# A change to a kernel

A Trainium2 kernel in Tile. Each change is traced through the code before it is run; then its result is given, and at the end why.

## The inputs

From the reference program:

~~~python
D_MODEL = 1024
BATCH = 1
SEQ = 256
DEPTH = 2
N_MIXERS = 4
RMS_EPS = 1e-6
LN_EPS = 1e-5
NEG_INF = -1e30
BIG = 1e9
D_FF = -(-8 * D_MODEL // (3 * 256)) * 256
CONV_WIDTH = 31
NSA_HEAD_DIM = 64
NSA_HEADS = D_MODEL // NSA_HEAD_DIM
NSA_KV_GROUPS = 4
NSA_CMP_BLOCK = 32
NSA_CMP_STRIDE = 16
NSA_SLC_BLOCK = 64
NSA_TOP_N = 16
NSA_LOCAL_BLOCKS = 2
NSA_WINDOW = 512
NSA_Q_CHUNK = 32
NSA_PROJ = NSA_HEADS * NSA_HEAD_DIM + 6 * NSA_KV_GROUPS * NSA_HEAD_DIM + 3 * NSA_HEADS
ROPE_THETA = 500000.0
ROPE_DIMS = NSA_HEAD_DIM // 4
S5_GROUP = 16
S5_STATE = 64
S5_N_GROUPS = D_MODEL // S5_GROUP
POOL_WINDOWS = (2, 4, 8, 16)
POOL_GROUP = D_MODEL // len(POOL_WINDOWS)
N_A_LAYERS = DEPTH // 2
N_B_LAYERS = DEPTH - N_A_LAYERS
N_META = 16
EPS = 1e-6
NEG_INF_2 = -1e30
D_FF_2 = 2816
GLA_HEADS = 4
GLA_DK = D_MODEL // 2 // GLA_HEADS
GLA_DV = D_MODEL // GLA_HEADS
GLA_QK = GLA_HEADS * GLA_DK
GLA_V = GLA_HEADS * GLA_DV
GLA_RANK = 16
GLA_TAU = 16.0
CHUNK = 64
N_Q_HEADS = 16
def setup_inputs(seed=0):
    out = dict(first_inputs(seed))
    for name, value in second_inputs(seed + 1).items():
        if name != "x":
            out[name + "_2"] = value
    return out
def setup_inputs(seed=0):
    import zlib
    import numpy as np
    out = dict(_drawn_inputs(seed))
    spreads = {}
    factors = {'nsa_q_gain': 8.0,
     'nsa_k_gain': 8.0,
     'nsa_cmp_pos': 6.304,
     'nsa_cmp_b1': 5.514,
     'gla_norm_2': 14.813,
     'kv_norm_2': 14.544,
     'swa_sinks_2': 48.154}
    for name, (base, spread) in spreads.items():
        noise = np.random.default_rng([zlib.crc32(name.encode()), seed]).standard_normal(out[name].shape)
        drawn = base * np.exp(spread * noise) if base else spread * noise
        out[name] = __import__('jax').numpy.asarray(drawn.astype(out[name].dtype))
    for name, factor in factors.items():
        out[name] = (out[name] * factor).astype(out[name].dtype)
    return out
~~~

## The kernel

This version passes the check below. Parts that the changes do not touch are left out, as marked.

~~~python
import math
from contextlib import ExitStack, contextmanager, nullcontext
import numpy as np
import concourse.bacc as _bacc
import concourse.bass as bass
import concourse.tile as tile
from concourse import mybir
F32 = mybir.dt.float32
F32R = mybir.dt.float32r
BF16 = mybir.dt.bfloat16
I32 = mybir.dt.int32
AF = mybir.ActivationFunctionType
ALU = mybir.AluOpType
AX = mybir.AxisListType
PSUM = bass.MemoryType.PSUM
P = 128
D = 1024
KD = D // P
SEQ = 256
NM = 16
L2 = SEQ + NM
FF = 2816
MF = FF // P
UW = 2048
CW = 31
EPS = 1e-6
LN_EPS = 1e-5
NEG = -1e30
def fm_units(w, order=None):
    k, m = w.shape
    t = w.reshape(k // P, P, m // P, P)
    if order is not None:
        t = t[:, :, order]
    t = t.transpose(2, 0, 1, 3).reshape(-1, UW // P, P, P)
    return np.ascontiguousarray(t.transpose(0, 2, 1, 3).reshape(-1, P, UW))
def tm_units(w):
    k, m = w.shape
    t = w.reshape(k // 512, 4, P, m // 512, 512).transpose(3, 0, 2, 1, 4)
    return np.ascontiguousarray(t.reshape(-1, P, UW))
def pairs(n):
    return [i // 2 + (i % 2) * (n // 2) for i in range(n)]
def cols(v):
    v = np.asarray(v)
    return np.moveaxis(v.reshape(v.shape[:-1] + (v.shape[-1] // P, P)), -1, 0)
# ... lines 45 to 103 left out
def shape_consts():
# ... lines 105 to 114 left out
    half = 8
    inv = (500000.0 ** (-np.arange(half) / half)).astype(f)
    from fractions import Fraction
    pi = Fraction(31415926535897932384626433832795028841971693993751, 10 ** 49)
# ... lines 119 to 124 left out
    tab = np.concatenate([inv, np.array(parts)]).astype(f)
# ... lines 126 to 132 left out
    o["rep"] = np.tile(np.eye(16, dtype=f), (1, 4))
    o["trig"] = np.ascontiguousarray(np.broadcast_to(tab, (P, 16)))
    return o
TAPS = {
# ... lines 137 to 145 left out
BANKS = dict.fromkeys("abcd", 2)
COMMON = ("fg", "fs", "fu", "sq", "sqacc", "rv", "ry", "rq", "r", "rr", "rtok", "pv", "tl")
class Pre:
    def __init__(self, b, src, gi, T, cols=None):
        self.b, self.src, self.gi, self.T, self.cols = b, src, gi, T, cols
        self.hi, self.lo, self.acc, self.k = [], [], None, 0
# ... lines 152 to 162 left out
        sq = b.small("sq", bufs=3)[:, :T]
# ... lines 164 to 173 left out
    def all(self):
        for _ in range(KD):
            self.feed()
        return self
NSA_FILL = {-1: 28, 0: 20, 1: 16, 2: 16, 3: 16, 4: 8, 5: 8, 6: 8, 7: 8, 8: 8, 9: 8}
SWA_FILL = {-1: 24, 0: 8, 1: 8, 2: 9}
SWA_Q1 = 5
NDUM = 20
NWARM = 28
class B:
    def __init__(self, tc, nc, a, ctx):
        self.tc, self.nc, self.a = tc, nc, a
        pool = lambda **k: ctx.enter_context(tc.tile_pool(**k))
# ... lines 187 to 197 left out
    def name(self, s):
        self.n += 1
        return f"{s}_{self.n}"
    def t(self, pool, shape, dt=F32, tag=None, **k):
        return pool.tile(shape, dt, tag=tag, name=self.name(tag), **k)
    def small(self, tag, n=L2, dt=F32, **k):
        return self.t(self.sp if tag in COMMON else self.ph, [P, n], dt, tag, **k)
    def big(self, *shape, tag="big", dt=F32, parts=P):
        return self.t(self.bp, [P] + list(shape), dt, tag, bufs=self.nbig[tag])[:parts]
    @contextmanager
    def phase(self, name, psum, **nbig):
        with ExitStack() as ctx:
            pool = lambda **k: ctx.enter_context(self.tc.tile_pool(reuse_waits="tile", **k))
            self.nps, self.nbig = psum, nbig
            self.nth = {}
            self.bp = pool(name=name + "_big", bufs=1)
            self.ph = pool(name=name + "_ph", bufs=2)
            yield
    def ps(self, use="pm"):
        n = self.nth.get(use, 0)
        self.nth[use] = n + 1
        groups = self.nps[use]
        tag = groups[n % len(groups)]
        return self.t(self.pp, [P, 512], F32, "ps" + tag, bufs=BANKS[tag])
    def after(self, i):
        return nullcontext() if i is None else self.tc.issue_after(i.ins)
    def pe(self, fn, *a, **k):
        with self.after(self.pe_last if self.pin else None):
            i = fn(*a, **k)
        if self.pin:
            self.pe_last = i
        return i
    def mm(self, *a, **k):
        return self.pe(self.nc.tensor.matmul, *a, **k)
    @contextmanager
    def pinned(self):
        self.pin, self.pe_last = True, None
        yield
        self.pin = False
# ... lines 237 to 260 left out
        self.mhalf = self.t(c, [P, 16], tag="mhalf")
# ... lines 262 to 314 left out
    def raw(self, pieces):
        raw = self.t(self.wp, [P, UW], F32, "raw")
        w = UW // pieces
        for i in range(pieces):
            self.nc.sync.dma_start(raw[:, i * w:(i + 1) * w], self.a["wall"][self.nu][:, i * w:(i + 1) * w])
        self.nu += 1
        return raw
    def wtile(self):
        if self.cur is None or self.cur[2] == UW // P:
            hi, lo = self.unit()
            self.cur = [hi, lo, 0]
        i = self.cur[2]
        self.cur[2] += 1
        return self.cur[0][:, i * P:(i + 1) * P], self.cur[1][:, i * P:(i + 1) * P]
    def linear(self, nm, nk, T, xhi, xlo, evac):
        nc = self.nc
        for m in range(nm):
            ps = self.ps()
            for k in range(nk):
                hi, lo = self.wtile()
                nc.tensor.matmul(ps[:, :T], lhsT=hi, rhs=xhi[k], start=(k == 0), stop=False)
                nc.tensor.matmul(ps[:, :T], lhsT=hi, rhs=xlo[k], start=False, stop=False)
                nc.tensor.matmul(ps[:, :T], lhsT=lo, rhs=xhi[k], start=False, stop=(k == nk - 1))
            evac(m, ps[:, :T])
    def split(self, hi, lo, src):
        i = self.nc.scalar.activation(hi, src, AF.Copy)
        return i, self.nc.vector.tensor_sub(lo, src, hi.bitcast(F32))
# ... lines 342 to 355 left out
        ps = self.ps("aux")[:, :T]
        nc.tensor.matmul(ps, lhsT=self.mean, rhs=acc, start=True, stop=False)
        self.last_mean = nc.tensor.matmul(ps, lhsT=self.mean, rhs=s, start=False, stop=True)
        return ps
    def keep_clock(self, n, after=None):
        ps = self.ps("aux")
        with self.after(after):
            for i in range(n):
                self.nc.tensor.matmul(ps[:, :2 * P], lhsT=self.idle[:, :P], rhs=self.idle, start=(i == 0), stop=(i == n - 1))
    def table(self, after, fn=AF.Abs_reciprocal_sqrt):
        t = self.small("tl", 1)
        return self.nc.scalar.activation(t, after[:, :1], fn)
    def rsqrt(self, ps, T, eps, tag="r", half=1.0):
        nc = self.nc
        y = self.small("ry")[:, :T]
        nc.scalar.activation(y, ps, AF.Abs_reciprocal_sqrt, bias=eps, scale=1.0)
        v = self.small("rv")[:, :T]
        e = EPS if eps is self.eps else LN_EPS
        nc.scalar.activation(v, ps, AF.Copy, bias=-0.5 * half * e, scale=-0.5 * half)
# ... lines 375 to 379 left out
        return r
    def pow_rsqrt(self, out, src, n, scale):
        nc = self.nc
        v = self.small("pv", 16)[:, :n]
        nc.vector.tensor_scalar(v, src, scale, EPS, op0=ALU.mult, op1=ALU.add)
        nc.gpsimd.tensor_tensor(out=out, in0=v, in1=self.mhalf[:, :n], op=ALU.pow)
    def residual(self, src, T, pre):
        nc = self.nc
        def done(m, ps):
            nc.vector.tensor_add(src[m], src[m], ps)
            pre.feed()
        return done
# ... lines 392 to 417 left out
    def ffn(self, pre, done):
        nc = self.nc
        T = pre.T
# ... lines 421 to 424 left out
        def evac(m, ps):
            i, s = divmod(m, 2)
            if s == 0:
                g = self.small("fg", bufs=2)[:, :T]
                nc.vector.tensor_mul(g, ps, r)
                st["s"] = self.small("fs", bufs=2)[:, :T]
                nc.scalar.activation(st["s"], g, AF.Silu)
                nc.gpsimd.tensor_mul(st["s"], st["s"], r)
                return
            if i % 4 == 0:
                big[:] = [self.big(4, L2, dt=F32R) for _ in range(2)]
            u = self.small("fu", bufs=2)[:, :T]
            nc.vector.tensor_mul(u, ps, st["s"])
            hi, lo = big[0][:, i % 4, :T], big[1][:, i % 4, :T]
            self.split(hi, lo, u)
            hhi.append(hi)
            hlo.append(lo)
        self.linear(2 * MF, KD, T, pre.hi, pre.lo, evac)
        self.linear(KD, MF, T, hhi, hlo, done)
    def conv(self, src, done):
        nc = self.nc
        T = SEQ
        H = CW - 1
# ... lines 448 to 474 left out
        self.late_consts()
        def taps_dve(c, j0, j1, bias):
            u = us[c]
            acc = self.big(T, tag="cy")
            if bias:
                nc.vector.tensor_scalar(acc, u[:, j0:j0 + T], wd[:, c, j0:j0 + 1], cc[:, 2, c:c + 1],
                                        op0=ALU.mult, op1=ALU.add)
            else:
                nc.vector.tensor_scalar(acc, u[:, j0:j0 + T], wd[:, c, j0:j0 + 1], None, op0=ALU.mult)
            for j in range(j0 + 1, j1):
                nc.vector.scalar_tensor_tensor(acc, u[:, j:j + T], wd[:, c, j:j + 1], acc, op0=ALU.mult, op1=ALU.add)
            return acc
        def taps_pool(c, j0, j1, bias):
            u = us[c]
            acc = self.big(T, tag="cy")
            if bias:
                nc.scalar.activation(acc, u[:, j0:j0 + T], AF.Identity, bias=cc[:, 2, c:c + 1], scale=wd[:, c, j0:j0 + 1])
            else:
                nc.scalar.activation(acc, u[:, j0:j0 + T], AF.Copy, scale=wd[:, c, j0:j0 + 1])
            for j in range(j0 + 1, j1):
                pr = self.big(T, tag="pr")
                nc.scalar.activation(pr, u[:, j:j + T], AF.Copy, scale=wd[:, c, j:j + 1])
                nc.gpsimd.tensor_add(acc, acc, pr)
            return acc
        def taps_pe(c, j0, j1, bias):
            ps = self.ps("tap")[:, :T]
            for j in range(j0, j1):
                nc.tensor.matmul(ps, lhsT=diag[c, j], rhs=us[c][:, j:j + T], start=(j == j0), stop=(j == j1 - 1))
            o = self.big(T, tag="cy")
            if bias:
                nc.scalar.activation(o, ps, AF.Identity, bias=cc[:, 2, c:c + 1], scale=1.0)
            else:
                nc.vector.tensor_copy(o, ps)
            return o
# ... lines 509 to 511 left out
        def taps(c, engines):
            for i, (e, j0, j1) in enumerate(TAPS[c]):
                if e in engines:
                    parts[c, i] = fn[e](c, j0, j1, i == 0)
        def evac(m, ps):
            c, s = divmod(m, 2)
            if s == 0:
                a = self.small("fu", bufs=2)[:, :T]
                nc.vector.tensor_mul(a, ps, r)
                st["a"] = a
                return
            g = self.small("fg", bufs=2)[:, :T]
            nc.vector.tensor_mul(g, ps, r)
            sg = self.small("fs", bufs=2)[:, :T]
            i = nc.scalar.activation(sg, g, AF.Sigmoid, bias=cc[:, 1, c:c + 1], scale=1.0)
            u = self.big(H + T, tag="u")
            nc.gpsimd.memset(u[:, :H], 0.0)
            nc.vector.scalar_tensor_tensor(u[:, H:], st["a"], cc[:, 0, c:c + 1], sg, op0=ALU.add, op1=ALU.mult)
            us.append(u)
            taps(c, ("dve", "pool"))
            if c == 0:
                return
            with self.after(i):
                for cj in todo[:-(-len(todo) // (KD - c))]:
                    dg = self.big(P, tag="dg")
                    nc.scalar.activation(dg, self.ident, AF.Copy, scale=wd[:, cj[0], cj[1]:cj[1] + 1])
                    diag[cj] = dg
                    todo.remove(cj)
# ... lines 540 to 562 left out
        for k in range(KD):
            nc.vector.tensor_sub(y[k], y[k], mu)
            sq = self.small("sq", bufs=3)[:, :T]
            nc.scalar.activation(sq, y[k], AF.Square)
            nc.tensor.matmul(var, lhsT=self.mean, rhs=sq, start=(k == 0), stop=(k == KD - 1))
        rs = self.rsqrt(var, T, self.lneps, tag="r")
        self.table(rs, AF.Silu)
        his, los = [], []
        for k in range(KD):
            z = self.small("fg", bufs=2)[:, :T]
            nc.vector.tensor_mul(z, y[k], rs)
            s = self.small("fs", bufs=2)[:, :T]
            nc.scalar.activation(s, z, AF.Silu, bias=cc[:, 4, k:k + 1], scale=cc[:, 3, k:k + 1])
            hi, lo = self.big(T, tag="chi", dt=F32R), self.big(T, tag="clo", dt=F32R)
            i = self.split(hi, lo, s)
# ... lines 578 to 582 left out
    def trig_tables(self):
        nc = self.nc
        v = nc.vector
        MG = float(1.5 * 2 ** 23)
# ... lines 587 to 590 left out
        a3 = ang.rearrange("p (t f) -> p t f", t=2)
        v.tensor_tensor(out=a3, in0=pf.unsqueeze(2).to_broadcast([P, 2, 8]),
                        in1=self.trig[:, None, :8].to_broadcast([P, 2, 8]), op=ALU.mult)
        pb = self.small("tpb", 2 * n, BF16, bufs=1)
        pp = self.small("tpp", 3 * n, bufs=1)
# ... lines 596 to 604 left out
        for c in range(8):
            v.tensor_scalar(x[:, c * 3 * n:(c + 1) * 3 * n], pp, self.trig[:, 8 + c:9 + c], None, op0=ALU.mult)
        def frac(o, i):
            y = self.small("ty", 8 * 3 * n, bufs=1)[:, :i.shape[1]]
            v.tensor_scalar(y, i, MG, None, op0=ALU.add)
            v.tensor_scalar(y, y, -MG, None, op0=ALU.add)
            v.tensor_sub(o, i, y)
        frac(x, x)
        tot = self.small("ttot", n, bufs=1)
        v.tensor_reduce(tot, x.rearrange("p (c n) -> p n c", n=n), axis=AX.X, op=ALU.add)
        two = self.small("ttwo", 2 * n, bufs=1)
        v.tensor_copy(two[:, n:], tot)
        v.tensor_scalar(two[:, :n], tot, 0.25, None, op0=ALU.add)
        frac(two, two)
        v.tensor_scalar(two, two, 0.4999999, -0.4999999, op0=ALU.min, op1=ALU.max)
        cs = self.small("tcs", 2 * n, bufs=1)
        nc.scalar.activation(cs, two, AF.Sin, scale=2.0 * math.pi)
        out = self.t(self.cp, [P, 2, 2, 16], tag="rope")
        for tb in range(2):
            c, s = cs[:, tb * 8:tb * 8 + 8], cs[:, n + tb * 8:n + tb * 8 + 8]
            v.tensor_copy(out[:, tb, 0, :8], c)
            v.tensor_copy(out[:, tb, 0, 8:], c)
            v.tensor_scalar(out[:, tb, 1, :8], s, -1.0, None, op0=ALU.mult)
            v.tensor_copy(out[:, tb, 1, 8:], s)
        self.rope = [out[:, tb] for tb in range(2)]
    def apply_rope(self, eng, x, nh, tab):
        a = self.small("ra", 128)[:, :nh * 16].rearrange("p (h d) -> p h d", d=16)
        b = self.small("rb", 128)[:, :nh * 16].rearrange("p (h d) -> p h d", d=16)
        bc = lambda i, lo, n: tab[:, i:i + 1, lo:lo + n].to_broadcast([P, nh, n])
        eng.tensor_mul(a, x[:, :, :16], bc(0, 0, 16))
        eng.tensor_mul(b[:, :, :8], x[:, :, 8:16], bc(1, 0, 8))
        eng.tensor_mul(b[:, :, 8:], x[:, :, :8], bc(1, 8, 8))
        eng.tensor_add(x[:, :, :16], a, b)
    def tm_chunk(self, cols, xhi, xlo, evac, mid=None):
        ws = [self.unit() for _ in range(2)]
        rest = []
        for i, c in enumerate(cols):
            ps = self.ps()
            for kk in range(KD):
                hi, lo = ws[kk // 4]
                q = slice(kk % 4 * 512, kk % 4 * 512 + 512)
                xh, xl = xhi[kk][:, c:c + P], xlo[kk][:, c:c + P]
                for a, w in ((xh, hi), (xl, hi), (xh, lo)):
                    self.mm(ps, lhsT=a, rhs=w[:, q], start=(kk == 0 and a is xh and w is hi),
                            stop=(kk == KD - 1 and w is lo))
                    yield rest
                if i and kk == mid:
                    self.do(rest)
            rest += evac(i, ps)
    @staticmethod
    def go(chunk, n=None):
        rest = []
        while n is None or n > 0:
            r = next(chunk, None)
            if r is None:
                break
            rest = r
            n = n and n - 1
        return rest
    @staticmethod
    def do(rest):
        while rest:
            rest.pop(0)()
    def head_norm(self, x, nh, gain):
        nc = self.nc
        sq = self.small("hsq", 512, bufs=1)[:, :nh * 64].rearrange("p (h d) -> p h d", d=64)
        nc.scalar.activation(sq, x, AF.Square)
        ss = self.small("hss", 16)[:, :nh]
        nc.vector.tensor_reduce(ss, sq, axis=AX.X, op=ALU.add)
        f = self.small("hf", 16)[:, :nh]
        self.pow_rsqrt(f, ss, nh, 1.0 / 64)
        nc.vector.tensor_mul(x, x, f.unsqueeze(2).to_broadcast([P, nh, 64]))
        nc.vector.tensor_mul(x, x, gain[:, None, :].to_broadcast([P, nh, 64]))
    def transposes(self, ins, evac, width=P, use="tp"):
        nc = self.nc
        ps = self.ps(use)
        for i, s in enumerate(ins):
            n = s.shape[0]
            f = 1
            for d in s.shape[1:]:
                f *= d
            self.pe(nc.tensor.transpose, ps[:f, i * width:i * width + n], s, self.ident[:n, :n])
        evac(ps)
    def dup_T(self, x, evac, n=P):
        nc = self.nc
        d = self.small("kd", 512).rearrange("p (h s d) -> p h s d", s=2, d=64)
        nc.vector.tensor_copy(d[:, :, 0], x)
        nc.gpsimd.tensor_copy(d[:, :, 1], x)
        return lambda: self.transposes([d[:n, g].rearrange("p s d -> p (s d)") for g in range(4)], evac, width=n,
                                       use="misc")
    def q_block(self, ps, scale, gain, tab, dst):
        nc = self.nc
        q = self.small("qr", 512).rearrange("p (h d) -> p h d", d=64)
        nc.scalar.activation(q, ps.rearrange("p (h d) -> p h d", d=64), AF.Copy, scale=scale)
        if gain is not None:
            self.head_norm(q, 8, gain)
        self.apply_rope(nc.gpsimd, q, 8, tab)
        return [lambda: self.transposes(
            [q[:, 2 * j:2 * j + 2].rearrange("p h d -> p (h d)") for j in range(4)],
            lambda t: nc.vector.tensor_copy(dst, t.rearrange("p (g t) -> p g t", g=4)), use="misc")]
    @staticmethod
    def units(half):
        u = [(1, [[4 * g, 4 * g + 2], [4 * g + 1, 4 * g + 3]], g) for g in (2 * half, 2 * half + 1)]
        return u + [(0, [[8 * half + s + 2 * i for i in range(4)] for s in range(2)], None)]
    def attend(self, jobs, fill, events, finish):
        nc = self.nc
        seq = [(j, s) for j in range(len(jobs)) for s in range(2)]
        ps_, pTs, out, prev = {}, {}, {}, {}
        def scores(j, s):
            half, (tb, banks, g), qT, kT, v, masks, softmax, last = jobs[j]
            heads = banks[s]
            n, nk = len(heads), len(masks) * P
            ps = self.ps("sc")[:, :n * nk].rearrange("p (h n) -> p h n", n=nk)
            pr = slice(64 * s, 64 * s + 64)
            end = max(i for i, m in enumerate(masks) if m is not None)
            for i, h in enumerate(heads):
                self.mm(ps[:, i], lhsT=qT[pr, (h % 8) // 2, tb * P:(tb + 1) * P], rhs=kT(h // 4)[pr, :nk],
                        start=True, stop=False)
                for kb, m in enumerate(masks):
                    if m is not None:
                        self.mm(ps[:, i, kb * P:(kb + 1) * P], lhsT=self.identb, rhs=m, start=False, stop=(kb == end))
            p = self.big(n, nk, tag="p")
            softmax(ps, p, heads)
            ps_[j, s] = p
        def turn(j, s):
            p, g = ps_.pop((j, s)), jobs[j][1][2]
            pT = pTs[j, s] = self.big(2, 2 * P, tag="pT")
            def evac(t):
                t = t.rearrange("p (f t) -> p f t", f=2)
                if s:
                    nc.scalar.activation(pT, t, AF.Copy)
                else:
                    nc.vector.tensor_copy(pT, t)
            self.transposes([p[:, i, f * P:(f + 1) * P] if g is not None else p[:, 2 * f + i]
                             for f in range(2) for i in range(2)], evac)
        def outputs(j):
            half, (tb, banks, g), qT, kT, v, masks, softmax, last = jobs[j]
            first = (half, tb) not in out
            if first:
                out[half, tb] = self.ps("o").rearrange("p (j t) -> p j t", j=4)
            o = out[half, tb]
            for f in range(2):
                gg = 2 * half + f if g is None else g
                js = slice(2 * (gg % 2), 2 * (gg % 2) + 2)
                for s in range(2):
                    self.mm(o[64 * s:64 * s + 64, js].rearrange("p j t -> p (j t)"), lhsT=v(0 if g is None else f, gg),
                            rhs=pTs[j, s][:, f], start=(first and f == 0), stop=False)
            if last:
                finish(half, tb, o)
        LAG = 2
# ... lines 755 to 765 left out
    def normalise(self, p, rc, pool):
        if pool:
            self.nc.gpsimd.tensor_mul(p, p, rc.unsqueeze(2).to_broadcast(list(p.shape)))
            return
        for i in range(p.shape[1]):
            self.nc.vector.tensor_scalar(p[:, i], p[:, i], rc[:, i:i + 1], None, op0=ALU.mult)
    def few_T(self, p):
        pT = self.small("cpT", 256)[:64].rearrange("p (g t) -> p g t", g=2)
        self.transposes([p[:, 4 * g:4 * g + 4].rearrange("p h n -> p (h n)") for g in range(2)],
                        lambda t: self.nc.scalar.activation(pT, t[:64, :256].rearrange("p (g t) -> p g t", g=2), AF.Copy))
        return pT
    def few_keys(self, o, pT, v, half):
        for j in range(4):
            vj = v[:, 2 * half + j // 2, 2 * (j % 2):2 * (j % 2) + 2]
            self.mm(o[:, j], lhsT=vj.rearrange("p i d -> p (i d)"), rhs=pT[:, j // 2], start=False, stop=(j == 3))
    def heads_done(self, o, st, half, tb):
        if tb:
            st[half] = [self.big(4, SEQ, tag="kT", dt=F32R) for _ in range(2)]
        hi, lo = [t[:, :, tb * P:(tb + 1) * P] for t in st[half]]
        self.split(hi, lo, o)
    def out_proj(self, st, done):
        hi, lo = [[st[k // 4][i][:, k % 4] for k in range(KD)] for i in range(2)]
        self.linear(KD, KD, SEQ, hi, lo, done)
    def nsa(self, pre, done):
        nc = self.nc
        cols = (0, P)
        T = pre.T
        G, R = 4, 4
        xhi, xlo = pre.hi, pre.lo
        rt = pre.r
        gain = lambda i: self.nsa_c[:, 32 + 64 * i:96 + 64 * i]
        posc = self.nsa_c[:, :32].rearrange("p (c l) -> p c l", c=2)
        w2 = self.nsa_w2
        kT, va = {}, {}
        def kv_evac(b):
            def f(tb, ps):
                k = self.small("kr", 256).rearrange("p (h d) -> p h d", d=64)
                nc.scalar.activation(k, ps[:, :256].rearrange("p (h d) -> p h d", d=64), AF.Copy,
                                     scale=rt[:, tb:tb + 1])
                v4 = ps[:, 256:].rearrange("p (h d) -> p h d", d=64)
                if b == 0:
                    v = self.small("vr", 256).rearrange("p (h d) -> p h d", d=64)
                else:
                    v = va[b][:, tb]
                nc.scalar.activation(v, v4, AF.Copy, scale=rt[:, tb:tb + 1])
                self.head_norm(k, 4, gain(1 + b))
                self.apply_rope(nc.gpsimd, k, 4, self.rope[tb])
                tok = slice(tb * P, (tb + 1) * P)
                if b:
                    return [self.dup_T(k, lambda t: nc.vector.tensor_copy(kT[b][:, :, tok],
                                                                          t.rearrange("p (g t) -> p g t", g=G)))]
                def put(c, copy):
                    def f(t):
                        t = t.rearrange("p (g t) -> p g t", g=G)
                        n = P - 16 * tb
                        copy(kT[0, c][:64, :, tb * P:tb * P + n], t[:64, :, :n])
                        n = 16 - 16 * tb
                        copy(kT[0, c][64:, :, tb * P - 16 + n:tb * P + P - 16], t[64:, :, n:])
                    return f
                return [self.dup_T(v, put(1, lambda o, i: nc.scalar.activation(o, i, AF.Copy))),
                        self.dup_T(k, put(0, nc.vector.tensor_copy))]
            return f
        def kv(b):
            if b == 0:
                for c in range(2):
                    kT[0, c] = self.big(G, T, tag="kT")
                    nc.gpsimd.tensor_copy(kT[0, c][:, :, T - 16:], posc[:, c, None, :].to_broadcast([P, G, 16]))
            else:
                kT[b] = self.big(G, T, tag="kT")
                va[b] = self.big(2, G, 64, tag="va")
            return self.tm_chunk(cols, xhi, xlo, kv_evac(b), None if b else KD - 3)
        qT = [self.big(4, T, tag="qT") for _ in range(2)]
        def proj_q(half):
            def evac(i, ps):
                tb = 1 - i
                return self.q_block(ps, rt[:, tb:tb + 1], gain(0), self.rope[tb], qT[half][:, :, tb * P:(tb + 1) * P])
            return self.tm_chunk(cols[::-1], xhi, xlo, evac)
        gate = []
        def gates():
            wg = self.big(KD * 48, tag="pT")
            wghi, wglo = self.big(KD * 48, tag="p", dt=F32R), self.big(KD * 48, tag="p", dt=F32R)
            nc.sync.dma_start(wg, self.a["nsa_wg"])
            self.split(wghi, wglo, wg)
            ps = self.ps("misc")[:48, :T]
            for k in range(KD):
                q = slice(k * 48, k * 48 + 48)
                self.mm(ps, lhsT=wghi[:, q], rhs=xhi[k], start=(k == 0), stop=False)
                self.mm(ps, lhsT=wghi[:, q], rhs=xlo[k], start=False, stop=False)
                self.mm(ps, lhsT=wglo[:, q], rhs=xhi[k], start=False, stop=(k == KD - 1))
            raw = self.big(T, tag="p", parts=48)
            nc.vector.tensor_copy(raw, ps)
            def evac(t):
                for tb in range(2):
                    gt = self.small("gate", 48)
                    nc.scalar.activation(gt, t[:, 48 * tb:48 * tb + 48], AF.Sigmoid, scale=rt[:, tb:tb + 1])
                    gate.append(gt)
            return lambda: self.transposes([raw[:, c:c + P] for c in cols], evac, width=48, use="misc")
        cmpd = {}
        def compress_1():
            w1 = self.t(self.wp, [P, UW], tag="raw")
            nc.sync.dma_start(w1, self.a["nsa_w1"])
            cmpd["w"] = w1.rearrange("p (c l e) -> p c l e", c=2, l=16)
        def compress_2(c):
            ps = self.ps("misc")[:64, :64]
            x = kT[0, c].rearrange("p g (n l) -> p g n l", l=16)
            for l in range(16):
                self.mm(ps, lhsT=cmpd["w"][:, c, l], rhs=x[:, :, :, l], start=(l == 0), stop=(l == 15))
            bias = self.small("cb", 1)[:64]
            nc.vector.tensor_add(bias, ps[:, 15:16], w2[:, 192 + c:193 + c])
            hd = cmpd["h", c] = self.small("hid", 60)[:64]
            nc.scalar.activation(hd.rearrange("p (g n) -> p g n", g=G), ps.rearrange("p (g n) -> p g n", g=G)[:, :, :15],
                                 AF.Gelu_apprx_tanh, bias=bias, scale=1.0)
            if c == 0:
                return
            hr = cmpd["r"] = self.small("hr", 256, bufs=1)[:64].rearrange("p (g i n) -> p g i n", g=G, i=R)
            nc.gpsimd.memset(hr, 0.0)
            h4 = hd.rearrange("p (g n) -> p g n", g=G)
            for i in range(R):
                nc.gpsimd.tensor_copy(hr[:, :, i, :15], h4)
        def compress_3():
            kc = cmpd["k"] = self.small("kc", 128, bufs=1).rearrange("p (g s n) -> p g s n", g=G, s=2)
            nc.gpsimd.memset(kc, 0.0)
            ps = self.ps("misc")[:, :60]
            self.mm(ps, lhsT=w2[:, :P], rhs=cmpd["h", 0], start=True, stop=True)
            for s in range(2):
                pr = slice(64 * s, 64 * s + 64)
                nc.vector.tensor_copy(kc[pr, :, s, :15], ps[pr].rearrange("p (g n) -> p g n", g=G))
            ps = self.ps("misc")[:64, :256]
            for g in range(G):
                self.mm(ps[:, g * 64:(g + 1) * 64], lhsT=cmpd["r"][:, g].rearrange("p i n -> p (i n)"),
                        rhs=w2[:, P:P + 64], start=True, stop=True)
            vbd = cmpd["v"] = self.big(G, R, 64, tag="kT", parts=64)
            hm = self.headmask.rearrange("p (i d) -> p i d", i=R)
            for g in range(G):
                nc.vector.tensor_mul(vbd[:, g], ps[:, None, g * 64:(g + 1) * 64].to_broadcast([64, R, 64]), hm)
        def cmp_probs(half, tb):
            kc = cmpd["k"]
            tok = slice(tb * P, (tb + 1) * P)
            ps = self.ps("misc")[:, :128].rearrange("p (h n) -> p h n", n=16)
            for i in range(4):
                self.mm(ps[:, 2 * i:2 * i + 2].rearrange("p h n -> p (h n)"), lhsT=qT[half][:, i, tok],
                                 rhs=kc[:, 2 * half + i // 2].rearrange("p s n -> p (s n)"), start=True, stop=True)
            s = self.small("cs", 128).rearrange("p (h n) -> p h n", n=16)
            mk = self.cmpmask[:, None, tb * 16:tb * 16 + 16].to_broadcast([P, 8, 16])
            ng = self.cmpmask[:, None, 32 + tb * 16:48 + tb * 16].to_broadcast([P, 8, 16])
            nc.vector.tensor_add(s, ps, ng)
            mx = self.small("cm", 8)
            nc.vector.tensor_reduce(mx, s, axis=AX.X, op=ALU.max)
            nc.gpsimd.tensor_sub(s, s, mx.unsqueeze(2).to_broadcast([P, 8, 16]))
            nc.scalar.activation(s, s, AF.Exp, scale=0.125)
            sm = self.small("cm", 8)
            nc.vector.tensor_reduce(sm, s, axis=AX.X, op=ALU.add)
            nc.vector.reciprocal(sm, sm)
            nc.vector.tensor_mul(sm, sm, gate[tb][:, 8 * half:8 * half + 8])
            nc.gpsimd.tensor_mul(s, s, mk)
            nc.gpsimd.tensor_mul(s, s, sm.unsqueeze(2).to_broadcast([P, 8, 16]))
            cmpd[half, tb] = s
        def few(half, tb):
            cmpd[half, tb] = self.few_T(cmpd[half, tb])
        def softmax(b, tb):
            def f(ps, p, heads):
                n = len(heads)
                m = self.small("am", 4, bufs=6)[:, :n]
                nc.vector.tensor_reduce(m, ps, axis=AX.X, op=ALU.max)
                nc.vector.tensor_scalar(m, m, -0.125, None, op0=ALU.mult)
                rc = self.small("arc", 4, bufs=4)[:, :n]
                for i in range(n):
                    nc.scalar.activation(p[:, i], ps[:, i], AF.Exp, bias=m[:, i:i + 1], scale=0.125,
                                         accum_out=rc[:, i:i + 1])
                nc.vector.reciprocal(rc, rc)
                hs = slice(heads[0], heads[-1] + 1, 2)
                nc.vector.tensor_mul(rc, rc, gate[tb][:, 16 * b:16 * b + 16][:, hs])
                self.normalise(p, rc, heads[0] % 2)
            return f
        def job(b, half, u):
            return (half, u, qT[half], lambda g: kT[b][:, g], lambda kb, g: va[b][:, kb, g],
                    [None] * u[0] + [self.masks[:, :P]], softmax(b, u[0]), b == 2 and (u[0] == 0 or u[2] == 2 * half + 1))
        st = {}
        def finish(half, tb, o):
            self.few_keys(o, cmpd[half, tb], cmpd["v"], half)
            self.heads_done(o, st, half, tb)
        chunks = {}
        def fill(step):
            left = NSA_FILL.get(step, 0)
            while left:
                c = next((c for c in ("kv0", "kv2", "q1") if c not in chunks or chunks[c][1] < 48), None)
                if c is None:
                    return
                if c not in chunks:
                    chunks[c] = [proj_q(1) if c == "q1" else kv(int(c[2])), 0, None]
                n = min(left, 48 - chunks[c][1])
                chunks[c][2] = self.go(chunks[c][0], n + (chunks[c][1] + n == 48))
                chunks[c][1] += n
                left -= n
# ... lines 960 to 975 left out
    def gla(self, pre, done):
        nc = self.nc
        H = 4
        T = pre.T
# ... lines 980 to 984 left out
        ps = self.ps()[:, :T]
# ... lines 986 to 993 left out
        def r_evac(off):
            def f(m, ps):
                g = self.small("fg", bufs=2)[:, :T]
                nc.vector.tensor_mul(g, ps, r)
                nc.scalar.activation(sr[(m + off) // 4][:, (m + off) % 4], g, AF.Silu)
            return f
        bc = self.big(H, L2)
        E = [self.big(H, L2) for _ in range(3)]
# ... lines 1002 to 1004 left out
        for h in range(H):
            ps = self.ps("gx")[:, :T]
            nc.tensor.matmul(ps, lhsT=self.gla_wg[:, h * P:h * P + P], rhs=lr, start=True, stop=True)
            nc.scalar.activation(ls[:, h], ps, AF.Abs, bias=bg[:, h:h + 1], scale=1.0)
            nc.vector.tensor_scalar(bc[:, h], ps, bg[:, h:h + 1], 0.0, op0=ALU.add, op1=ALU.min)
        nc.scalar.activation(ls, ls, AF.Exp, scale=-1.0)
        nc.scalar.activation(ls, ls, AF.Ln, bias=1.0, scale=1.0)
        for h in range(H):
            nc.vector.tensor_sub(ls[:, h], bc[:, h], ls[:, h])
            nc.vector.tensor_tensor_scan(bc[:, h], self.reset[:, :T], ls[:, h], 0.0, op0=ALU.mult, op1=ALU.add)
            nc.gpsimd.tensor_sub(dd[:, h, :16], bc[:, h, 15:16].to_broadcast([P, 16]), bc[:, h, :16])
            b3 = bc[:, h, 16:].rearrange("p (c t) -> p c t", t=64)
            nc.gpsimd.tensor_sub(dd[:, h, 16:].rearrange("p (c t) -> p c t", t=64),
                                 b3[:, :, 63:64].to_broadcast([P, 4, 64]), b3)
            for i, (s_, sc) in enumerate(((bc, 1 / 16), (bc, -1 / 16), (dd, 1 / 16))):
                nc.scalar.activation(E[i][:, h], s_[:, h], AF.Exp, scale=sc)
            nc.gpsimd.tensor_copy(dec[:, h, :1], E[0][:, h, 15:16])
            nc.gpsimd.tensor_copy(dec[:, h, 1:], E[0][:, h, 16:].rearrange("p (c t) -> p c t", t=64)[:, :, 63])
# ... lines 1023 to 1025 left out
        def project(h, st):
            def evac(m, ps):
                if m < 2:
                    v = self.small(f"gv{m}")
                    nc.vector.tensor_mul(v, ps, r)
                    st[f"v{m}"] = v
                elif m == 2:
                    st["q"] = self.small("gq")
                    nc.vector.scalar_tensor_tensor(st["q"], ps, float(128 ** -0.5), E[0][:, h], op0=ALU.mult, op1=ALU.mult)
                else:
                    st["ke"] = self.small("gke")
                    nc.vector.tensor_mul(st["ke"], ps, E[2][:, h])
                    st["k"] = self.small("gk")
                    nc.vector.tensor_mul(st["k"], ps, E[1][:, h])
            self.linear(4, KD, T, xhi, xlo, evac)
        def head(h, st):
# ... lines 1042 to 1045 left out
            pm = self.ps("gx")[:16, :384].rearrange("p (j d) -> p j d", j=3)
            for j, x in enumerate((st["v0"], st["v1"], ke)):
                for b, c in enumerate(blocks):
                    nc.tensor.transpose(ps[:, b, j] if j < 2 else pk[:, b], x[:, c:c + P], self.ident)
                nc.tensor.transpose(pm[:, j], x[:, :16], self.ident)
# ... lines 1051 to 1055 left out
            pa = self.ps("gx")[:, :272]
            for b, c in enumerate(blocks):
                nc.tensor.matmul(pa[:, b * P:(b + 1) * P], lhsT=k[:, c:c + P], rhs=q[:, c:c + P], start=True, stop=True)
            nc.tensor.matmul(pa[:16, 256:], lhsT=k[:, :16], rhs=q[:, :16], start=True, stop=True)
# ... lines 1060 to 1063 left out
            S = [None]
            rows = (None, (0, 0), (0, 64), (1, 0))
            for n in range(4):
# ... lines 1067 to 1076 left out
                else:
                    nc.vector.scalar_tensor_tensor(s, S[n], dec[:, h, n:n + 1], pkv, op0=ALU.mult, op1=ALU.add)
                S.append(s)
            po = []
            ms = self.ps("aux")[:, :T]
            for j in range(2):
                o = self.ps("gx")[:, :T]
                nc.tensor.matmul(o[:, :16], lhsT=mt[:, j], rhs=at[:16, 256:], start=True, stop=True)
                for b, c in enumerate(blocks):
                    nc.tensor.matmul(o[:, c:c + P], lhsT=vt[:, b, j], rhs=at[:, b * P:(b + 1) * P], start=True, stop=False)
                    for i in range(2):
                        cc = c + 64 * i
                        nc.tensor.matmul(o[:, cc:cc + 64], lhsT=S[1 + 2 * b + i][:, j * P:(j + 1) * P],
                                         rhs=q[:, cc:cc + 64], start=False, stop=(i == 1))
                sq = self.small("sq", bufs=3)[:, :T]
                nc.scalar.activation(sq, o, AF.Square)
                nc.tensor.matmul(ms, lhsT=self.meandv, rhs=sq, start=(j == 0), stop=(j == 1))
                po.append(o)
            rr = self.rsqrt(ms, T, self.eps, tag="rr")
            for j in range(2):
                t = self.small("go", bufs=4)[:, :T]
                nc.vector.scalar_tensor_tensor(t, po[j], gh[:, j:j + 1], rr, op0=ALU.mult, op1=ALU.mult)
                st[f"o{j}"] = t
        def finish(h, st):
            for j in range(2):
                i = 2 * h + j
                if i % 4 == 0:
                    ob[:] = [self.big(4, L2, dt=F32R) for _ in range(2)]
                u = st[f"o{j}"]
                hi, lo = ob[0][:, i % 4], ob[1][:, i % 4]
                nc.vector.tensor_mul(u, u, sr[i // 4][:, i % 4])
                self.split(hi, lo, u)
                ohi.append(hi)
                olo.append(lo)
# ... lines 1111 to 1122 left out
    def shared_kv(self, pre):
        nc = self.nc
        G, R = 4, 4
        rt = pre.r
        rope = self.rope2.rearrange("p (b i d) -> p b i d", b=3, i=2)
# ... lines 1128 to 1134 left out
        def evac(i, ps):
            n = P if i < 2 else 16
            k = self.small("kr", 256).rearrange("p (h d) -> p h d", d=64)
            p4 = ps.rearrange("p (s h d) -> p s h d", s=2, d=64)
            nc.scalar.activation(k, p4[:, 0], AF.Copy, scale=rt[:, i:i + 1])
            dst = v[:, i] if i < 2 else vm
            nc.scalar.activation(dst, p4[:n, 1], AF.Copy, scale=rt[:n, i:i + 1])
            self.apply_rope(nc.gpsimd, k, G, rope[:, i])
            def put(t):
                t = t[:, :G * n].rearrange("p (g n) -> p g n", g=G)
                if i < 2:
                    nc.vector.tensor_copy(kT[:, :, i], t)
                    return
                for s in range(2):
                    pr = slice(64 * s, 64 * s + 64)
                    nc.vector.tensor_copy(kM[pr, :, s], t[pr])
            self.dup_T(k, put, n)()
            if i == 2:
                pr = self.ps("misc")[:64, :256]
                nc.tensor.matmul(pr, lhsT=self.rep, rhs=vm.rearrange("p g d -> p (g d)"), start=True, stop=True)
                hm = self.headmask.rearrange("p (i d) -> p i d", i=R)
                for g in range(G):
                    nc.vector.tensor_mul(vM[:, g], pr[:, None, g * 64:(g + 1) * 64].to_broadcast([64, R, 64]), hm)
            return []
        self.go(self.tm_chunk(pre.cols, pre.hi, pre.lo, evac))
    def swa(self, pre, done):
        nc = self.nc
        G, R = 4, 4
        cols = (0, P)
        T = pre.T
        rt = pre.r
        rope = self.rope2.rearrange("p (b i d) -> p b i d", b=3, i=2)
        kT, kM, v, vM = self.skv
        qT = [self.big(4, T, tag="qT") for _ in range(2)]
        o, st, sm, pm = {}, {}, {}, {}
        def meta_scores(half, tb):
            ps = self.ps("misc")[:, :128]
            for i in range(4):
                self.mm(ps[:, 32 * i:32 * i + 32], lhsT=qT[half][:, i, tb * P:(tb + 1) * P],
                                 rhs=kM[:, 2 * half + i // 2].rearrange("p s n -> p (s n)"), start=True, stop=True)
            s = self.small("ms", 128, bufs=4).rearrange("p (h n) -> p h n", n=16)
            nc.vector.tensor_scalar(s, ps.rearrange("p (h n) -> p h n", n=16), 0.125, None, op0=ALU.mult)
            m = self.small("mm", 8, bufs=4)
            nc.vector.tensor_reduce(m, s, axis=AX.X, op=ALU.max)
            nc.vector.tensor_max(m, m, self.sinks[:, 8 * half:8 * half + 8])
            sm[half, tb] = s, m
        def softmax(half, tb):
            def f(ps, p, heads):
                s, mm = sm[half, tb]
                n = len(heads)
                hs = slice(heads[0], heads[-1] + 1, 2)
                h8 = slice(heads[0] - 8 * half, heads[-1] + 1 - 8 * half, 2)
                m = self.small("am", 4, bufs=6)[:, :n]
                nc.vector.tensor_reduce(m, ps, axis=AX.X, op=ALU.max)
                nc.vector.scalar_tensor_tensor(m, m, 0.125, mm[:, h8], op0=ALU.mult, op1=ALU.max)
                nm = self.small("anm", 4, bufs=6)[:, :n]
                nc.vector.tensor_scalar(nm, m, -1.0, None, op0=ALU.mult)
                rc = self.small("arc", 4, bufs=4)[:, :n]
                for i in range(n):
                    nc.scalar.activation(p[:, i], ps[:, i], AF.Exp, bias=nm[:, i:i + 1], scale=0.125,
                                         accum_out=rc[:, i:i + 1])
                e = self.small("cs", 68, bufs=4)[:, :n * 17].rearrange("p (h n) -> p h n", n=17)
                nc.gpsimd.tensor_add(e[:, :, :16], s[:, h8], nm.unsqueeze(2).to_broadcast([P, n, 16]))
                nc.gpsimd.tensor_sub(e[:, :, 16], self.sinks[:, hs], m)
                nc.scalar.activation(e, e, AF.Exp)
                es = self.small("aes", 4, bufs=4)[:, :n]
                nc.vector.tensor_reduce(es, e, axis=AX.X, op=ALU.add)
                nc.vector.tensor_add(rc, rc, es)
                nc.vector.reciprocal(rc, rc)
                self.normalise(p, rc, heads[0] % 2)
                if (half, tb) not in pm:
                    pm[half, tb] = self.small("pm", 128, bufs=4).rearrange("p (h n) -> p h n", n=16)
                nc.gpsimd.tensor_mul(pm[half, tb][:, h8], e[:, :, :16], rc.unsqueeze(2).to_broadcast([P, n, 16]))
            return f
        def job(half, u):
            tb = u[0]
            return (half, u, qT[half], lambda g: kT[:, g].rearrange("p b t -> p (b t)"), lambda kb, g: v[:, kb, g],
                    [self.masks[:, P:]] * tb + [self.masks[:, :P]], softmax(half, tb), tb == 0 or u[2] == 2 * half + 1)
        def few(half, tb):
            pm[half, tb] = self.few_T(pm[half, tb])
        def finish(half, tb, o):
            self.few_keys(o, pm[half, tb], vM, half)
            self.heads_done(o, st, half, tb)
        def proj_q(half):
            def evac(i, ps):
                tb = 1 - i
                return self.q_block(ps, rt[:, tb:tb + 1], None, rope[:, tb], qT[half][:, :, tb * P:(tb + 1) * P])
            return self.tm_chunk(cols[::-1], pre.hi, pre.lo, evac)
        q1 = {}
        def fill(step):
            n = SWA_FILL.get(step, 0)
            if n:
                q1["rest"] = self.go(q1["c"], n)
# ... lines 1228 to 1238 left out
    def all(self, ctx):
# ... lines 1240 to 1267 left out
        self.kvp = ctx.enter_context(self.tc.tile_pool(name="skv", bufs=1, reuse_waits="tile"))
# ... lines 1269 to 1277 left out
        def finish(k):
            (nc.sync if k % 2 else nc.scalar).dma_start(self.a["out"][k], src[k])
        with self.phase("m1b", lin, big=12, y=2):
            self.ffn(p10, self.postnorm(src, 15, SEQ, 0.5, finish))
def build(tc, nc, a):
    with ExitStack() as ctx:
        B(tc, nc, a, ctx).all(ctx)
def kernel(**inputs):
    from concourse.bass_utils import run_bass_kernel_spmd
    arrays = layout({k: np.asarray(v) for k, v in inputs.items()})
    nc = _bacc.Bacc("TRN2", target_bir_lowering=False, num_devices=1)
    a = {n: nc.dram_tensor(n, v.shape, mybir.dt.from_np(v.dtype), kind="ExternalInput").ap() for n, v in arrays.items()}
    a["out"] = nc.dram_tensor("out", (KD, P, SEQ), F32, kind="ExternalOutput").ap()
    with tile.TileContext(nc, schedule_with_timeline_sim=True) as tc:
        build(tc, nc, a)
    r = run_bass_kernel_spmd(nc, [arrays], core_ids=[0])
    out = np.asarray(r.results[0]["out"]).reshape(D, SEQ)
    return np.ascontiguousarray(out.T)[None]
~~~

## The check

Each version is built for the chip and then run in the instruction-level simulator with its race detector on. The run must end, and the outputs must be finite and agree with the reference within bounds. A version can fail by a data race, a semaphore race, a deadlock, NaN or inf, wrong values, a read of memory that it has not written, or a refusal by the build. The simulator fills memory that was never written with NaN and refuses most reads of bytes that still belong to an earlier tile. Tile gives a tile its slot at its first write; tiles of one tag take their slots in the order in which the code first writes them, while other ready work may be reordered; a deadlock over slots is found when the kernel is built.

## Change 1, to the kernel above

~~~diff
--- before.py
+++ after.py
@@ -692,13 +692,21 @@
         nc.gpsimd.tensor_copy(d[:, :, 1], x)
         return lambda: self.transposes([d[:n, g].rearrange("p s d -> p (s d)") for g in range(4)], evac, width=n,
                                        use="misc")
-    def q_block(self, ps, scale, gain, tab, dst):
+    def q_block(self, ps, scale, gain, tab, dst, f=None):
         nc = self.nc
         q = self.small("qr", 512).rearrange("p (h d) -> p h d", d=64)
         nc.scalar.activation(q, ps.rearrange("p (h d) -> p h d", d=64), AF.Copy, scale=scale)
         if gain is not None:
-            self.head_norm(q, 8, gain)
+            sq = self.small("hsq", 512, bufs=1).rearrange("p (h d) -> p h d", d=64)
+            nc.scalar.activation(sq, q, AF.Square)
+            nc.vector.tensor_mul(q, q, gain[:, None, :].to_broadcast([P, 8, 64]))
         self.apply_rope(nc.gpsimd, q, 8, tab)
+        if gain is not None:
+            ss = self.small("hss", 16)[:, :8]
+            nc.vector.tensor_reduce(ss, sq, axis=AX.X, op=ALU.add)
+            nc.vector.tensor_scalar(ss, ss, 64 * EPS, None, op0=ALU.add)
+            nc.gpsimd.tensor_tensor(out=f[0], in0=ss, in1=self.mhalf[:, :8], op=ALU.pow)
+            nc.gpsimd.tensor_scalar(f[1], f[0], -1.0, None, op0=ALU.mult)
         return [lambda: self.transposes(
             [q[:, 2 * j:2 * j + 2].rearrange("p h d -> p (h d)") for j in range(4)],
             lambda t: nc.vector.tensor_copy(dst, t.rearrange("p (g t) -> p g t", g=4)), use="misc")]
@@ -835,10 +843,13 @@
                 va[b] = self.big(2, G, 64, tag="va")
             return self.tm_chunk(cols, xhi, xlo, kv_evac(b), None if b else KD - 3)
         qT = [self.big(4, T, tag="qT") for _ in range(2)]
+        qf = {}
         def proj_q(half):
             def evac(i, ps):
                 tb = 1 - i
-                return self.q_block(ps, rt[:, tb:tb + 1], gain(0), self.rope[tb], qT[half][:, :, tb * P:(tb + 1) * P])
+                qf[half, tb] = [self.small("qf", 8, bufs=8) for _ in range(2)]
+                return self.q_block(ps, rt[:, tb:tb + 1], gain(0), self.rope[tb], qT[half][:, :, tb * P:(tb + 1) * P],
+                                    qf[half, tb])
             return self.tm_chunk(cols[::-1], xhi, xlo, evac)
         gate = []
         def gates():
@@ -853,11 +864,15 @@
                 self.mm(ps, lhsT=wghi[:, q], rhs=xlo[k], start=False, stop=False)
                 self.mm(ps, lhsT=wglo[:, q], rhs=xhi[k], start=False, stop=(k == KD - 1))
             raw = self.big(T, tag="p", parts=48)
+            nrt = self.small("nrt", 2, bufs=1)
+            nc.vector.tensor_scalar(nrt, rt, -1.0, None, op0=ALU.mult)
             nc.vector.tensor_copy(raw, ps)
             def evac(t):
                 for tb in range(2):
                     gt = self.small("gate", 48)
-                    nc.scalar.activation(gt, t[:, 48 * tb:48 * tb + 48], AF.Sigmoid, scale=rt[:, tb:tb + 1])
+                    nc.scalar.activation(gt, t[:, 48 * tb:48 * tb + 48], AF.Exp, scale=nrt[:, tb:tb + 1])
+                    nc.vector.tensor_scalar(gt, gt, 1.0, None, op0=ALU.add)
+                    nc.vector.reciprocal(gt, gt)
                     gate.append(gt)
             return lambda: self.transposes([raw[:, c:c + P] for c in cols], evac, width=48, use="misc")
         cmpd = {}
@@ -873,8 +888,15 @@
             bias = self.small("cb", 1)[:64]
             nc.vector.tensor_add(bias, ps[:, 15:16], w2[:, 192 + c:193 + c])
             hd = cmpd["h", c] = self.small("hid", 60)[:64]
-            nc.scalar.activation(hd.rearrange("p (g n) -> p g n", g=G), ps.rearrange("p (g n) -> p g n", g=G)[:, :, :15],
-                                 AF.Gelu_apprx_tanh, bias=bias, scale=1.0)
+            x, y = hd.rearrange("p (g n) -> p g n", g=G), self.small("gel", 60)[:64]
+            nc.vector.tensor_scalar(x, ps.rearrange("p (g n) -> p g n", g=G)[:, :, :15], bias, None, op0=ALU.add)
+            nc.vector.tensor_mul(y, hd, hd)
+            nc.vector.tensor_scalar(y, y, 0.044715, 1.0, op0=ALU.mult, op1=ALU.add)
+            nc.vector.tensor_mul(y, y, hd)
+            nc.scalar.activation(y, y, AF.Exp, scale=-2.0 * math.sqrt(2.0 / math.pi))
+            nc.vector.tensor_scalar(y, y, 1.0, None, op0=ALU.add)
+            nc.vector.reciprocal(y, y)
+            nc.vector.tensor_mul(hd, hd, y)
             if c == 0:
                 return
             hr = cmpd["r"] = self.small("hr", 256, bufs=1)[:64].rearrange("p (g i n) -> p g i n", g=G, i=R)
@@ -908,11 +930,12 @@
             s = self.small("cs", 128).rearrange("p (h n) -> p h n", n=16)
             mk = self.cmpmask[:, None, tb * 16:tb * 16 + 16].to_broadcast([P, 8, 16])
             ng = self.cmpmask[:, None, 32 + tb * 16:48 + tb * 16].to_broadcast([P, 8, 16])
-            nc.vector.tensor_add(s, ps, ng)
+            nc.vector.tensor_mul(s, ps, qf[half, tb][0].unsqueeze(2).to_broadcast([P, 8, 16]))
+            nc.vector.tensor_add(s, s, ng)
             mx = self.small("cm", 8)
             nc.vector.tensor_reduce(mx, s, axis=AX.X, op=ALU.max)
             nc.gpsimd.tensor_sub(s, s, mx.unsqueeze(2).to_broadcast([P, 8, 16]))
-            nc.scalar.activation(s, s, AF.Exp, scale=0.125)
+            nc.scalar.activation(s, s, AF.Exp)
             sm = self.small("cm", 8)
             nc.vector.tensor_reduce(sm, s, axis=AX.X, op=ALU.add)
             nc.vector.reciprocal(sm, sm)
@@ -925,12 +948,14 @@
         def softmax(b, tb):
             def f(ps, p, heads):
                 n = len(heads)
+                h8 = [h % 8 for h in heads]
+                up, down = qf[heads[0] // 8, tb]
                 m = self.small("am", 4, bufs=6)[:, :n]
                 nc.vector.tensor_reduce(m, ps, axis=AX.X, op=ALU.max)
-                nc.vector.tensor_scalar(m, m, -0.125, None, op0=ALU.mult)
+                nc.vector.tensor_mul(m, m, down[:, h8[0]:h8[-1] + 1:2])
                 rc = self.small("arc", 4, bufs=4)[:, :n]
-                for i in range(n):
-                    nc.scalar.activation(p[:, i], ps[:, i], AF.Exp, bias=m[:, i:i + 1], scale=0.125,
+                for i, h in enumerate(h8):
+                    nc.scalar.activation(p[:, i], ps[:, i], AF.Exp, bias=m[:, i:i + 1], scale=up[:, h:h + 1],
                                          accum_out=rc[:, i:i + 1])
                 nc.vector.reciprocal(rc, rc)
                 hs = slice(heads[0], heads[-1] + 1, 2)
~~~

### Trace

1. Hunks in order.
- `q_block`: `head_norm` is replaced by Square into `hsq`, a gain multiply, rope, a reduce into `hss`, and GpSimd pow and negate into `f[0]`, `f[1]`.
- `proj_q` (nsa): new tag `qf`, [P,8], bufs=8, two tiles per call.
- `gates`: new `nrt` [P,2]; Sigmoid becomes Exp, add 1, reciprocal on `gate` [P,48].
- `compress_2`: Gelu becomes a chain on `hid` and new tag `gel` [64,60], with one Exp.
- `cmp_probs`: PSUM scores times `qf[..][0]`, then the mask add; Exp scale 1.
- `softmax`: max times `down`; Exp scale is `up[:, h:h+1]`.

2. Is the normaliser the same number? The old factor is (ss/64 + EPS)^p followed by 0.125. The name `pow_rsqrt` and its use in `head_norm` give p = -0.5; the fill of `mhalf` is left out. (ss/64+EPS)^-0.5 = 8·(ss+64·EPS)^-0.5, and times 0.125 this is (ss+64·EPS)^-0.5, which is `f[0]`. So dropping 0.125 is right. Rope is linear within a head and token, so a scalar per (token, head) may be applied later. The gain still comes before rope, as it did. The algebra agrees.

3. Does the Square see q before the gain? `activation(sq, q, AF.Square)` is traced before `tensor_mul(q, q, gain...)`; Tile tracks that write-after-read on `qr` and emits the wait. `hsq` has bufs=1 and is shared with `head_norm` for k. Its reader `tensor_reduce(ss, sq)` reads only `sq` and is traced inside the same call, so the slot is released without depending on any later `hsq` tile. `gain` is None in `swa`, so `f=None` is never indexed there.

4. Layout of the factor. `f[0]` has tokens of block tb on partitions and 8 heads of the half in columns. Scores use `lhsT=qT[pr, (h % 8) // 2, tb*P:(tb+1)*P]`, so output partitions are the same tokens. Transposed pair j holds heads 2j (rows 0-63) and 2j+1 (rows 64-127). In `cmp_probs`, matmul i writes heads 2i, 2i+1 through the `s` blocks of `kc`, so column h of `ps` is local head h and meets `f[0][:, h]`. The indices line up.

5. Head slices in `softmax`. half 0, g=0: banks [0,2] and [1,3]; slices 0:3:2 and 1:4:2, two columns each, n=2. half 1, g=3: [12,14] gives h8 [4,6], slice 4:7:2, and `heads[0] // 8` = 1. tb=0, half 1, s=1: heads 9,11,13,15, h8 1,3,5,7, slice 1:8:2, four columns. All lie within 8 columns.

6. Softmax values. `up` is positive, so max(ps)·up is the maximum of the scaled row, and the exponent is up·ps − up·max. It is at most a rounding error above 0. Masked entries: the mask is added in PSUM before scaling; its value is left out. If it is NEG = -1e30, up is at most (6.4e-5)^-0.5 = 125, giving -1.25e32, finite. With |q| of order 8, up is near 0.1 and the mask acts as before. In `cmp_probs` the mask is added after the scaling; a fully masked row gives s−mx = 0 and exp 1 at its maximum, so the sum is at least 1, then `mk` zeroes it.

7. Slots of `qf`. `proj_q` runs for 2 halves × 2 blocks × 2 tiles = 8 tiles against bufs=8, and `nsa` has one `qf`. No slot is reused, so no slot wait arises. Each tile is fully written in `q_block`.

8. Is `qf[half, tb]` defined before its first read? It is set in the same `evac` call that returns the deferred transpose writing `qT[half][..., tb]`. Each reader of `qf` follows a matmul reading that `qT` block, and the deferred write is traced after `evac`. The job order is left out; the printed lines tie the key to data written later than it. No missing key.

9. `nrt`. `rt` is `pre.r`, whose shape is left out. The printed lines index `rt[:, tb:tb+1]` for tb 0,1, with cols (0,P). In `shared_kv` it has three columns, so the width follows the column list, which suggests [P,2] here. A wider view would be refused at `tensor_scalar(nrt, rt, ...)`; nothing printed shows one. This stays a small open risk.

10. Gate Exp. The argument is −rt·logit, the normalised gate logit negated. fp32 exp overflows above about 88.7. No input factor touches the nsa gate weights or, by name, the first block's norm; an RMS-normalised input against such weights gives order-1 logits. `gate` tiles (bufs 2, two tiles) are updated in place on VectorE, in SBUF. The Exp reads PSUM with a pointer scale as the Sigmoid did. Finite.

11. Gelu chain, form. 0.5x(1+tanh u) = x/(1+exp(−2u)) with u = √(2/π)·x(1+0.044715x²). The code builds y = x(1+0.044715x²) and uses scale −2√(2/π) = −1.596. Correct form. `x` views `hd` as 4×15 = 60 columns, all written before `tensor_mul(y, hd, hd)`. The first op has one PSUM input and an SBUF pointer scalar on partitions 0-63; the others have both inputs at partition 0. `gel` has 2 tiles in 2 slots.

12. Gelu chain, range. Exp overflows when y < −88.7/1.596 = −55.6. x = −10 gives y = −54.7; x = −10.1 gives −56.2. So the threshold is near x = −10.1. How large is x? For c=0 the input is `head_norm(k, 4, gain(0+1))`, unit RMS times the k gain, and `nsa_k_gain` is scaled by 8.0. The base draw is left out; a gain near 1 gives entries of RMS 8. Sixteen matmuls contract 128 rows each, 2048 terms; weights at fan-in scale give a pre-activation spread near 8. `bias` adds the position term (factor 6.304) and b1 (factor 5.514). With spread 8, x < −10.1 has probability near 10 percent, over 64 × 60 = 3840 values: several hundred cases. Even at spread 4 about 20 remain. So `activation(y, y, AF.Exp, ...)` writes +inf into `gel`.

13. Where does the inf go? `tensor_scalar(y, y, 1.0)` keeps inf; `reciprocal` gives 0; `tensor_mul(hd, hd, y)` gives −0, the right limit under IEEE rules. The output could therefore be finite and correct. The Trainium skill does not say what VectorE's reciprocal returns for inf. No clamp precedes the Exp, so an inf stands in SBUF for two instructions and is read by both.

14. Legality and space. GpSimd pow and `tensor_scalar` touch SBUF only. `tensor_mul(s, ps, qf...)` has one PSUM input. Growth is 8×32 B, 2×240 B and 8 B per partition before padding; no sum is needed.

15. Weighing. Ordering, slots and indices close in steps 2-8 and 11. Step 9 is a minor build risk. The one fault found is the overflow of step 12, independent of schedule but resting on an estimated spread. It counts if non-finite values on the way stop the run; a pass is possible if only the outputs are judged, by step 13. The forecast is an inf at the Exp in `compress_2` for c=0.

Verdict before the run: it produces NaN or inf (chance of passing: 36 in 100).

### Result

The version produced NaN or inf.

~~~text
NonfiniteError: dt.float32@gel_782_4469_set:[[60, 64], [1, 60]]_acted has 409 nonfinite elements, 10.651041666666666%
~~~

## Trying a fix

Step 12 found it: 409 of the 64 × 60 = 3840 entries of a `gel` tile, its 10.65 percent, are nonfinite as the Exp in `compress_2` leaves them. The exponent needs a bound before that Exp; the Exp of `gates` has the same unbounded form and needs one too.

~~~diff
--- before.py
+++ after.py
@@ -871,5 +871,6 @@
                 for tb in range(2):
                     gt = self.small("gate", 48)
-                    nc.scalar.activation(gt, t[:, 48 * tb:48 * tb + 48], AF.Exp, scale=nrt[:, tb:tb + 1])
+                    nc.vector.tensor_scalar(gt, t[:, 48 * tb:48 * tb + 48], nrt[:, tb:tb + 1], 80.0, op0=ALU.mult, op1=ALU.min)
+                    nc.scalar.activation(gt, gt, AF.Exp)
                     nc.vector.tensor_scalar(gt, gt, 1.0, None, op0=ALU.add)
                     nc.vector.reciprocal(gt, gt)
@@ -894,4 +895,5 @@
             nc.vector.tensor_scalar(y, y, 0.044715, 1.0, op0=ALU.mult, op1=ALU.add)
             nc.vector.tensor_mul(y, y, hd)
+            nc.vector.tensor_scalar(y, y, -50.0, None, op0=ALU.max)
             nc.scalar.activation(y, y, AF.Exp, scale=-2.0 * math.sqrt(2.0 / math.pi))
             nc.vector.tensor_scalar(y, y, 1.0, None, op0=ALU.add)
~~~

With y at least -50 the exponent is at most 79.8, so Exp stays near 5e34 and the reciprocal near 2e-35, both finite; the product differs from the true Gelu by a negligible amount. The gate exponent stops at 80 likewise. No tile or slot is added, and the new operations work in place on VectorE. The build already passed, so the main risk is a wrong value or a race later in the attention that the early stop hid. Chance of passing: 86 in 100.

The patched version passed the check.

The run confirms that the version with both bounds passes; it was not run on a chip. The `gel` bound removes the inf that the message reports and keeps the Gelu rewrite. The `gates` bound was not tested alone, so its need is not proven. The forecast's "the new operations work in place on VectorE" holds for `y` only: the gate operation reads `t` in PSUM and writes `gt`. Nothing of the change is given up.

## Why change 1 failed

The deciding rule comes from the message: a non-finite activation result stops the run, whatever later instructions make of it. Before the change `AF.Gelu_apprx_tanh` went straight from the sums in `ps`, with `bias`, to `hd`, so no exponential was stored in a tile. Harm on a chip is not settled: under IEEE rules 1/inf is 0 and the product a correct −0, but that was not run.

The trace in hindsight. Step 12 decided it, and its arithmetic holds. Its estimate of near 10 percent came close to the count in the message, though it rested on a gain base and weight scale that are left out. The message names a `gel` tile but not its `c`, and the calls of `compress_2` are left out, so the forecast's c=0 is not confirmed. The result settles the doubt of steps 13 and 15: the run stops at the inf itself, before `reciprocal`. It also settles step 9: the build accepted `nrt`. Step 2 rested on the unseen fill of `mhalf`, and step 8 on the unseen job order; the patched version, which keeps those lines, supports both. Step 10's "Finite" rested on unseen weight scales; the patched version bounds the gate Exp as well, so the patched run does not confirm it.

To carry over. When an activation such as Gelu is rewritten as x/(1+exp(−z)), compute the input at which the exponent −z passes about 88.7 and compare it with the spread that the input scale factors produce. An inf in the intermediate tile counts as a failure even where the following reciprocal would cancel it.
